# A change to a kernel

A Trainium2 kernel in Tile. Each change is traced through the code before it is run; then its result is given, and at the end why.

## The inputs

From the reference program:

~~~python
D_MODEL = 1024
BATCH = 1
SEQ = 256
DEPTH = 1
CHUNK = 64
Q_BLOCK = 128
EPS = 1e-6
DA_HEADS = 8
DA_HEAD_DIM = 64
DA_WIDTH = DA_HEADS * 2 * DA_HEAD_DIM
ROPE_THETA = 10000.0
ML_HEADS = 4
ML_WIDTH = D_MODEL
ML_HEAD_DIM = ML_WIDTH // ML_HEADS
CONV_WIDTH = 4
D_FF = 2816
FFN_RES = 0.5
N_MOD = 9
DEPTH_2 = 2
N_A_LAYERS = DEPTH_2 // 2
N_B_LAYERS = DEPTH_2 - N_A_LAYERS
A_HEADS = 8
A_HEAD_DIM = 128
A_WIDTH = A_HEADS * A_HEAD_DIM
A_CONV = 4
A_CHUNK = 64
B_HEADS = 16
B_GROUPS = 2
B_HPG = B_HEADS // B_GROUPS
B_HEAD_DIM = 64
B_WIDTH = B_HEADS * B_HEAD_DIM
N_BRANCH = 3
L_CMP = 32
CMP_STRIDE = 16
CMP_HIDDEN = 256
L_SLC = 64
N_SEL = 16
WINDOW = 512
Q_BLOCK_2 = 64
NUM_BUCKETS = 32
MAX_DISTANCE = 128
NEG_INF = -1e30
SEL_BOOST = 1e9
_drawn_inputs = setup_inputs
def setup_inputs(seed=0):
    out = dict(first_inputs(seed))
    for name, value in second_inputs(seed + 1).items():
        if name != "x":
            out[name + "_2"] = value
    return out
def setup_inputs(seed=0):
    import zlib
    import numpy as np
    out = dict(_drawn_inputs(seed))
    spreads = {}
    factors = {'lambda_q1': 8.0,
     'lambda_q2': 2.896,
     'g_subln': 4.116,
     'conv_b': 7.572,
     'ml_skip': 7.213,
     'g_mlnorm': 6.043,
     'g_ff2': 2.91,
     'rel_bias_2': 5.956,
     'ada_b_2': 3.386,
     'norm_g_2': 8.0,
     'a_onorm_g_2': 8.0,
     'kv_norm_g_2': 8.0,
     'cmp_pos_k_2': 8.0,
     'cmp_pos_v_2': 8.0,
     'cmp_k_w1_2': 4.665,
     'cmp_k_w2_2': 4.783,
     'final_g_2': 2.9}
    for name, (base, spread) in spreads.items():
        noise = np.random.default_rng([zlib.crc32(name.encode()), seed]).standard_normal(out[name].shape)
        drawn = base * np.exp(spread * noise) if base else spread * noise
        out[name] = __import__('jax').numpy.asarray(drawn.astype(out[name].dtype))
    for name, factor in factors.items():
        out[name] = (out[name] * factor).astype(out[name].dtype)
    return out
~~~

## The kernel

This version passes the check below. Parts that the changes do not touch are left out, as marked.

~~~python
import math
from contextlib import ExitStack, contextmanager, nullcontext
import numpy as np
import concourse.bass as bass
import concourse.tile as tile
from concourse import mybir
from concourse._compat import with_exitstack
F32 = mybir.dt.float32
F32R = mybir.dt.float32r
AF = mybir.ActivationFunctionType
OP = mybir.AluOpType
AX = mybir.AxisListType.X
P = 128
T = 256
D = 1024
# ... lines 16 to 21 stand in the diff
    return np.asarray(v).reshape(-1, P).T
def _stream(w):
    w = np.asarray(w)
    k, n = w.shape[0] // P, w.shape[1] // P
    if k == KD:
# ... lines 27 to 52 left out
def _constants():
# ... lines 54 to 58 left out
    cos, sin = np.cos(ang).astype(np.float32), np.sin(ang).astype(np.float32)
    c["cos"] = np.tile(cos, (4, 1))
# ... lines 61 to 111 left out
def pack(inp):
# ... lines 113 to 117 left out
    for s in "12":
        wg = g[f"w{s}_gate"][0].reshape(D, KF, P)
        wu = g[f"w{s}_up"][0].reshape(D, KF, P)
        gu = np.stack([wg, wu], 2).reshape(D, 2 * FF)
# ... lines 122 to 153 left out
    kv = g["kv_w_2"].reshape(D, 6, 2, 64)
# ... lines 155 to 195 left out
def tile_kernel(ctx: ExitStack, tc: tile.TileContext, a, stages=ALL, dbg=None):
    nc = tc.nc
    dbg = dbg or {}
    cp = ctx.enter_context(tc.tile_pool(name="const", bufs=1))
    wp = ctx.enter_context(tc.tile_pool(name="weights", bufs=2))
    kp = ctx.enter_context(tc.tile_pool(name="work", bufs=2))
    pp = ctx.enter_context(tc.tile_pool(name="psum", bufs=1, space=bass.MemoryType.PSUM))
    up = ctx.enter_context(tc.tile_pool(name="u", bufs=1))
    early = ctx.enter_context(ExitStack())
    ap = early.enter_context(tc.tile_pool(name="ada", bufs=1))
    def big(sp, name, dt=F32, n=KD, w=T, tag=None):
        return sp.tile([P, n, w], dt, name=name, tag=tag or name)
    def small(name, w=T, bufs=2, pool=None, tag=None):
        return (pool or kp).tile([P, w], F32, name=name, bufs=bufs, tag=tag or name)
    rings = {"mm": [0, 1, 2], "ss": [3], "sc": [4, 5], "ot": [6, 7]}
    turn = {}
    def bank(name, ring, shape=(P, 512)):
        i = turn[ring] = turn.get(ring, -1) + 1
        b = rings[ring][i % len(rings[ring])]
        return pp.tile(list(shape), F32, name=name, tag=f"b{b}", bufs=1)
    def mmbank(name="mm", tag="mm"):
        return bank(name, tag, (P, 2, T))
    def pbank(name, tag, bufs, shape=(P, 512)):
        return bank(name, tag, shape)
    vec = cp.tile([P, NVEC], F32, name="vec")
    def V(n, i=0, w=None):
        o, ww = VEC[n]
        return vec[:, o + i:o + i + (w or 1)]
    held = []
    held_sel = []
    pins = []
    norm = []
    last = {}
# ... lines 229 to 233 left out
    def C(n):
        o, w = CST[n]
        t, o0 = next((t_, l_) for l_, r_, t_ in reversed(held) if l_ <= o < r_)
        return t[:, o - o0:o - o0 + w]
# ... lines 238 to 250 left out
    gw = cp.tile([P, 16], F32, name="gw")
# ... lines 252 to 254 left out
    def mod(i, k=0, w=1):
        return mods[:, 8 * i + k:8 * i + k + w]
    def dv(n, k=0, w=1):
        return der[:, DER[n] + k:DER[n] + k + w]
    ada_jobs = [8 * m + k for k in range(8) for m in (1, 0)] + [8 * m + k for m in ADA_ORDER for k in range(8)]
    ada_at = [0]
    ada_rate = [1.0, 0.0]
    RAW = 5
    WH = 5
    WL = 4
    ZLOW = 2000
    pool_on = [False]
# ... lines 267 to 271 left out
        src = a["cs"][len(csrc):len(csrc) + 1]
# ... lines 273 to 281 left out
        ps = [bank("pc1", "ot") for _ in range(2)]
# ... lines 283 to 289 left out
    def ada_load():
# ... lines 291 to 303 left out
        raw = ap.tile([P, D], F32, name="araw", bufs=2)
        last["araw"] = nc.sync.dma_start(raw, a["wada2"][i - 72] if l else a["wada"][i])
        pend.append((i, l, raw))
    def ada_step():
        if not pend:
            ada_load()
        i, l, raw = pend.pop(0)
        nc.vector.scalar_tensor_tensor(raw, raw, 0.5 if l else 1.0, crow[l], op0=OP.mult, op1=OP.mult, accum_out=mods[:, i:i + 1])
        m, k = divmod(i, 8)
        bias = lambda k, w: V("ada_b_2", i // 8 * 8 - 72 + k, w) if l else V("b_ada", i // 8 * 8 + k, w)
        ks, w = 0, 8
# ... lines 315 to 330 left out
    def ada_until(n):
        while ada_at[0] - len(pend) < n:
            ada_step()
# ... lines 334 to 351 left out
    def wblock(src, half=None, behind=()):
        n = src.shape[-1]
        out = []
        pinned = bool(pins)
        for o in range(0, n, 8 * P):
            if half is not None and o != half * 8 * P:
                continue
            raw = wp.tile([P, 8 * P], F32, name="raw", tag="raw", bufs=RAW)
            with after(*behind):
                nc.sync.dma_start(raw, src[:, o:o + 8 * P])
            wh = wp.tile([P, 8 * P], F32R, name="wh", tag="wh", bufs=WH)
            wl = wp.tile([P, 8 * P], F32R, name="wl", tag="wl", bufs=WL)
            pin = after(*(pins.pop(0) if pins else ()))
            with pin:
                copy = last["wh" if not o else "wh2"] = nc.scalar.copy(wh, raw)
                eng = nc.gpsimd if o and pool_on[0] else nc.vector
                split = eng.tensor_tensor(wl, raw, wh.bitcast(F32), op=OP.subtract)
            out.append((wh, wl))
        ada_low(copy, last["u7D"] if pinned and "u7D" in last else split)
        return out
    def mm3(out, w, o, x, k, start, stop):
        wh, wl = w
        xh, xl = x
        nc.tensor.matmul(out, wh[:, o:o + P], xh[k], start=start, stop=False, skip_group_check=True)
        nc.tensor.matmul(out, wh[:, o:o + P], xl[k], start=False, stop=False, skip_group_check=True)
        last["PE"] = nc.tensor.matmul(out, wl[:, o:o + P], xh[k], start=False, stop=stop, skip_group_check=True)
    def gemm(src, nblk, x, consumer, kt=KD, tag="mm", order=None, alone=None):
        if kt == KD:
            order = order or list(range(KD))
            for b in range(nblk):
                wb = wblock(src[b])
# ... lines 383 to 395 left out
        ps = None
# ... lines 397 to 409 left out
    def gemm_x(src, nblk, x, consumer):
        xh, xl = x
        for j in range(nblk // 2):
            ps = [mmbank().rearrange("p a b -> p (a b)") for _ in range(2)]
            for b in range(2):
                for hf, (wh, wl) in enumerate(wblock(src[2 * j + b])):
                    for kk in range(2):
                        k = 4 * b + 2 * hf + kk
                        for i, (x_, w_) in enumerate(((xh, wh), (xh, wl), (xl, wh))):
                            for t in range(2):
                                nc.tensor.matmul(ps[t], x_[k][:, t * P:(t + 1) * P], w_[:, kk * 512:(kk + 1) * 512],
                                                 start=(k == 0 and i == 0), stop=(k == KD - 1 and i == 2),
                                                 skip_group_check=True)
            for t in range(2):
                consumer(j, t, ps[t])
    def col_rstd(ss_cols, n, scale):
        r = small("rcol", 16)
        nc.scalar.activation(r[:, :n], ss_cols, AF.Sqrt, bias=epsc, scale=scale)
        r2 = small("rcol2", 16)
        nc.vector.reciprocal(r2[:, :n], r[:, :n])
# ... lines 430 to 436 stand in the diff
            last["rmsA"] = nc.scalar.activation(r[:, 2 * j:2 * j + 2],
                                                ps[:, :2 * n].rearrange("p (t j) -> p t j", j=n)[:, :, j], AF.Sqrt,
                                                bias=eps2 if j else epsc, scale=1.0 / D)
        last["rmsD"] = nc.vector.reciprocal(r[:, :2 * n], r[:, :2 * n])
        pins[:] = ready or [(), (), (), ("u1A", "u1D")]
        pb = pbank("psb", ring, 1)
        bcast_cols(pb, r, (2 * n - 2, 2 * n - 1))
        return pb[:, :T], r
    def first_norm(sp, silu):
        sq = big(sp, "sq0")
        for i in range(0, KD, 2):
            act = nc.scalar.activation(sq[:, i:i + 2], h[:, i:i + 2], AF.Square)
            if i:
                nc.vector.tensor_add(sq[:, 0:2], sq[:, 0:2], sq[:, i:i + 2])
        last["fold"] = nc.vector.tensor_add(sq[:, 0], sq[:, 0], sq[:, 1])
        with tc.issue_after(act.ins):
            silu()
        ps = pbank("pss", "ss", 1)
# ... lines 455 to 469 stand in the diff
            for j in reversed(range(n)):
                w = weights(k) if j else 1.0
                if k:
                    nc.vector.scalar_tensor_tensor(acc[j], sq, w, acc[j], op0=OP.mult, op1=OP.add)
                else:
                    nc.vector.tensor_scalar(acc[j], sq, w, None, op0=OP.mult)
        def close(ready=None):
            ps = pbank("pss", ring, 1)
# ... lines 478 to 511 stand in the diff
        for k in range(KD):
            part(k)
        return u
    def resid(gate):
        def one(n, ps):
            nc.vector.scalar_tensor_tensor(h[:, n], ps, gate(n), h[:, n], op0=OP.mult, op1=OP.add)
            norm[0][0](n)
        def two(n, ps):
            for j in range(2):
                nc.vector.scalar_tensor_tensor(h[:, n + j], ps[:, j], gate(n + j), h[:, n + j], op0=OP.mult,
                                               op1=OP.add)
            for j in range(2):
                norm[0][0](n + j)
        return {"consumer": two, "alone": one}
    def spreader(pool, name, n):
        m = 32 + n
        r16 = pool.tile([m, T], F32R, name=name)
        if n % 32:
            nc.scalar.activation(r16, ones[0:m], AF.Copy, scale=0.0)
# ... lines 531 to 533 left out
        def spread(ps, i):
            return nc.tensor.matmul(ps, held_sel[-1][0:m, i:i + 1].to_broadcast([m, P]), r16, start=True, stop=True)
        return fill, spread
    def selector(pool):
# ... lines 538 to 545 stand in the diff
            for e in engines:
                if e in last:
                    st_.enter_context(tc.issue_after(last[e].ins))
            yield
# ... lines 550 to 560 stand in the diff
        gh = [big(sp, f"gh{i}", F32R, n=(8, 8, 6)[i]) for i in range(3)]
        gl = [big(sp, f"gl{i}", F32R, n=(8, 8, 6)[i]) for i in range(3)]
        ghk = [gh[k // 8][:, k % 8] for k in range(KF)]
        glk = [gl[k // 8][:, k % 8] for k in range(KF)]
        def consume(n, ps):
            f = n // 2
            s = small("fs", bufs=2, pool=sp)
            nc.scalar.activation(s, ps[:, 0], AF.Silu)
            g32 = small("fg", bufs=2, pool=sp)
            nc.vector.tensor_mul(g32, ps[:, 1], s)
            nc.scalar.copy(ghk[f], g32)
            nc.vector.tensor_sub(glk[f], g32, ghk[f].bitcast(F32))
        if head is not None:
# ... lines 574 to 576 left out
            pss = [bank("mm", r, (P, 2, T)) for r in ("mm", "mm", "mm", "sc", "sc", "ot", "ot", "ss")]
            for k in range(KD):
# ... lines 579 to 583 left out
                if not k:
                    pins[:] = [("u0T",), ("u0T",)]
                    with after("u0A"):
                        nc.scalar.copy(rb_, rb)
                wb = wblock(head[k], behind=("araw",))
                for b in range(8):
                    for n in range(2):
                        mm3(pss[b][:, n], wb[b // 4], (2 * (b % 4) + n) * P, u, k, k == 0 and n == 0, k == KD - 1)
                    if k == KD - 1:
                        consume(2 * b, pss[b])
# ... lines 594 to 610 stand in the diff
            nc.sync.dma_start(lam4, bass.AP(tensor=a["lam4"].tensor, offset=a["lam4"].offset,
                                            ap=[[0, P], [64, 4], [1, 64]]))
# ... lines 613 to 633 left out
        def cons_xm(n, ps):
            s2 = slice(n, n + 2)
            nc.scalar.copy(xmh[:, s2], ps)
            nc.vector.tensor_sub(xml[:, s2], ps, xmh[:, s2].bitcast(F32))
            for j in range(2):
                i = n + j
                cv = small("cv", pool=wk, bufs=3, tag="t1")
                nc.scalar.activation(cv, ps[:, j], AF.Identity, bias=V("conv_b", i), scale=V("conv_w", 24 + i))
                for s in (1, 2, 3):
                    nc.vector.scalar_tensor_tensor(cv[:, s:], ps[:, j, :T - s], V("conv_w", 8 * (3 - s) + i),
                                                   cv[:, s:], op0=OP.mult, op1=OP.add)
                nc.scalar.activation(xc[:, i], cv, AF.Silu)
            nc.scalar.copy(xch[:, s2], xc[:, s2])
            nc.vector.tensor_sub(xcl[:, s2], xc[:, s2], xch[:, s2].bitcast(F32))
        qr = [sp.tile([P, T], F32, name=f"qr{i}", tag=f"ya{i}") for i in range(8)]
        kr = [sp.tile([P, T], F32, name=f"kr{i}", tag=f"yb{i}") for i in range(8)]
        def cons_rope(n, ps, dst, scale):
            raw = wk.tile([P, 2, T], F32, name="rraw", bufs=4, tag="t2a")
            nc.scalar.activation(raw, ps, AF.Copy, scale=scale)
            sw = wk.tile([P, 2, T], F32, name="rsw", bufs=3, tag="t2b")
# ... lines 654 to 667 stand in the diff
        rings["mm"] = [0, 1, 2]
        ml = {}
        for typ, nm, tag in ((2, "v", "xm"), (0, "q", "xmh"), (1, "k", "xml")):
            x_ = (tiles(xmh), tiles(xml)) if nm == "v" else (tiles(xch), tiles(xcl))
            d_ = big(sp, "m" + nm, tag=tag)
            ml[nm] = d_
            w = wblock(a["wml"][typ])
            for hd in range(4):
                ps = mmbank()
# ... lines 677 to 692 left out
        r0, r1, r2 = (rows[:, i] for i in range(3))
# ... lines 694 to 696 left out
        nc.scalar.activation(r2, r2, AF.Exp, scale=-1.0)
        nc.scalar.activation(r2, r2, AF.Ln, bias=1.0)
# ... lines 699 to 703 left out
        nc.scalar.activation(r2, r2, AF.Exp, scale=-1.0)
# ... lines 705 to 731 left out
        for hd in range(4):
            pb = pbank("mpb", "ot", 2)
# ... lines 734 to 757 left out
        dn = sp.tile([P, 3, 8], F32, name="dn")
# ... lines 759 to 766 left out
        for hd in range(4):
# ... lines 768 to 776 left out
            sq = msqs[:, hd]
# ... lines 778 to 800 left out
        def attend(hd):
            e = E2[:, hd % 2]
            st_ = small("dst", w=12, pool=wk)
            for m in range(2):
# ... lines 805 to 808 left out
                for i, (t, o, ext) in enumerate(((0, 0, P), (1, P, T))):
                    j = 2 * i + m
                    x_ = e[:, m, o:o + ext]
# ... lines 812 to 822 left out
            pt = pbank("dpt", "ot", 2)
# ... lines 824 to 834 left out
            sq = sp.tile([P, T], F32, name=f"dsq{hd}", tag=f"yb{hd}")
# ... lines 836 to 851 left out
        def mlstm_out(hd):
            pb = pbank("mpb2", "ot", 2)
            spread1(pb[:, :T], hd)
            y = wk.tile([P, 2, T], F32, name="my", bufs=4, tag="t2a")
            for e in range(2):
                i = 2 * hd + e
                nc.vector.scalar_tensor_tensor(y[:, e], hcell[:, i], V("g_mlnorm", i), pb[:, :T], op0=OP.mult,
                                               op1=OP.mult)
                nc.vector.scalar_tensor_tensor(y[:, e], xc[:, i], V("ml_skip", i), y[:, e], op0=OP.mult, op1=OP.add)
            nc.vector.scalar_tensor_tensor(y, tho[:, 2 * hd:2 * hd + 2], 1.0, y, op0=OP.add, op1=OP.mult)
            s2 = slice(2 * hd, 2 * hd + 2)
            nc.scalar.copy(yhb[:, s2], y)
            nc.vector.tensor_sub(ylb[:, s2], y, yhb[:, s2].bitcast(F32))
        ada_rate[0] = 1.5
        for hd in range(8):
            attend(hd)
            if hd % 2:
                gate(tho, 0, hd // 2)
                if hd > 2:
                    mlstm_out(hd // 2 - 1)
        for b in range(4):
            gate(tha, 1, b)
            if b == 0:
                mlstm_out(3)
                srow = small("srow", pool=wk, bufs=3, tag="t1")
# ... lines 877 to 884 left out
            for hd in (2 * b, 2 * b + 1):
                pb = pbank("dpb", "ot", 2)
                spread2(pb[:, :T], hd)
                y = small("dy", pool=wk, bufs=3, tag="t1")
                nc.vector.scalar_tensor_tensor(y, o32[hd], gsub, pb[:, :T], op0=OP.mult, op1=OP.mult)
                yh = sp.tile([P, T], F32R, name=f"yah{hd}", tag=f"yb{hd}")
                nc.scalar.copy(yh, y)
                nc.vector.tensor_sub(yal[hd], y, yh.bitcast(F32))
                yah.append(yh)
        rings["sc"] = [4, 5]
        show("ya", yah[0].bitcast(F32))
        for b in range(4):
            gate(thb, 2, b)
        rings["mm"] = [0, 1, 2]
        ada_rate[0] = 0.7
        mh = big(sp, "mgh", F32R, tag="xm")
        mlo = big(sp, "mgl", F32R, tag="tho")
        hold = {}
        def cons_a(n, ps):
            t_ = wk.tile([P, 2, T], F32, name="mga", bufs=4, tag="t2a")
            nc.vector.scalar_tensor_tensor(t_, tha[:, n:n + 2], 1.0, ps, op0=OP.add, op1=OP.mult)
            hold[n] = t_
        def cons_b(n, ps):
            t_ = wk.tile([P, 2, T], F32, name="mgb", bufs=3, tag="t2b")
            nc.vector.scalar_tensor_tensor(t_, thb[:, n:n + 2], 1.0, ps, op0=OP.add, op1=OP.mult)
            nc.vector.scalar_tensor_tensor(t_, t_, 0.5, hold[n], op0=OP.mult, op1=OP.add)
            nc.scalar.copy(mh[:, n:n + 2], t_)
            nc.vector.tensor_sub(mlo[:, n:n + 2], t_, mh[:, n:n + 2].bitcast(F32))
# ... lines 913 to 933 stand in the diff
        pqk = pbank("pqk", "ss", 1, (P, 2, T))
        sqs = []
        def cons_qkv(n, ps):
            hd = n // 2
            if hd < 8:
                src = (hd, 8 + hd)
                dst = [q8[:, hd], k8[:, hd]]
            else:
                src = (n, n + 1)
                dst = [vv[n - 16], vv[n - 15]]
            cv = wk.tile([P, 2, T], F32, name="cv", bufs=2)
            cw = lambda i: cwh[:, i:i + 1]
            for j in range(2):
                i = src[j]
                nc.scalar.activation(cv[:, j], ps[:, j], AF.Copy, scale=cw(72 + i))
                for s in (1, 2, 3):
                    nc.vector.scalar_tensor_tensor(cv[:, j, s:], ps[:, j, :T - s], cw(24 * (3 - s) + i),
                                                   cv[:, j, s:], op0=OP.mult, op1=OP.add)
            th = wk.tile([P, 2, T], F32, name="th", bufs=4)
            nc.scalar.activation(th, cv, AF.Tanh)
            for j in range(2):
                nc.vector.scalar_tensor_tensor(dst[j], th[:, j], 1.0, cv[:, j], op0=OP.add, op1=OP.mult)
            if hd < 8:
                for j in range(2):
                    nc.scalar.activation(th[:, j], dst[j], AF.Square)
                    sqs.append(th[:, j])
                if hd % 2:
                    g, i = divmod(hd // 2, 2)
                    for o in range(4):
                        nc.tensor.matmul(pqk[32 * o:32 * o + 32, g], onehot[:, i], sqs[o], start=i == 0, stop=i == 1,
                                         skip_group_check=True)
# ... lines 965 to 971 stand in the diff
            mm3(ps[:, 0], w[0], k * P, u, k, k == 0, k == KD - 1)
        with tc.high_priority(-100):
            rows = sp.tile([8, 2, T], F32, name="drow")
            e1 = wk.tile([8, T], F32, name="drow1", tag="X", bufs=2)
            x_ = sp.tile([8, T], F32, name="drow2")
# ... lines 977 to 1011 left out
        def key_norms(g):
# ... lines 1013 to 1016 left out
            pss = pbank("pqs", "sc", 2, (P, 2, 2, 4))
# ... lines 1018 to 1054 left out
        def tokens(hd):
            if hd == 0:
                nc.scalar.activation(sk, sk, AF.Sqrt)
            pv = pbank("pv", "sc", 2, (P, 3, P))
# ... lines 1059 to 1093 left out
        def qkv_block(b):
            gemm(a["wqkv"][b:b + 1], 1, u, lambda n, ps: cons_qkv(2 * b, ps))
        qkv_block(3)
        rings["mm"] = [0, 1, 2]
        key_norms(0)
        for i in range(4):
            qkv_block(4 + i)
            prep(i)
        blocks(0)
# ... lines 1103 to 1111 stand in the diff
        prep(7)
# ... lines 1113 to 1121 stand in the diff
        TU = [wk.tile([P, 2, 2, P], F32, name=f"TU{i}") for i in range(8)]
        for g in range(2):
            hs = range(4 * g, 4 * g + 4)
# ... lines 1125 to 1138 stand in the diff
                for c_ in range(2):
                    (nc.gpsimd if c_ else nc.vector).tensor_mul(TU[hd][:, c_].rearrange("p t (a b) -> p t a b", a=8),
                                         TC[:, :, 8 * g + 4 * c_ + hd % 4, None, :].to_broadcast([P, 2, 8, 16]),
                                         bd16[:, None].to_broadcast([P, 2, 8, 16]))
            for lev in (16, 32):
                for hd in hs:
                    tu = TU[hd]
                    pP = pbank("pP", "sc", 2, (P, 2, P))
# ... lines 1147 to 1153 left out
                    last["tu"] = nc.vector.tensor_sub(tu[:, :, 0], tu[:, :, 0], pT)
# ... lines 1155 to 1159 left out
            lo, hi = slice(0, 64), slice(64, P)
            for hd in hs:
                tu = TU[hd]
# ... lines 1163 to 1190 left out
        yh = big(sp, "yh", F32R, tag="k8")
        yl = big(sp, "yl", F32R, tag="vv")
# ... lines 1193 to 1196 left out
        def finish(g):
            rows_ = wk.tile([P, T], F32, name="orow", tag="X", bufs=2)
            nc.scalar.copy(rows_, pso[:, g])
            pc = pbank("poq", "sc", 2, (P, 2, 4))
# ... lines 1201 to 1212 left out
            for o, n in ((0, 1), (1, 1), (2, 2)) if g == 0 else ((0, 2), (2, 2)):
                hd = 4 * g + o
                pb = pbank("dpb", "sc", 2, (P, 2, T))
# ... lines 1216 to 1225 left out
        for hd in range(8):
# ... lines 1227 to 1232 left out
            sq = TU[hd][:, 1].rearrange("p a b -> p (a b)")
            nc.scalar.activation(sq, po[:, :T], AF.Square)
            o32.append(o)
            if hd % 4 == 3:
                with after("sp0"):
                    for i in range(4):
# ... lines 1239 to 1245 stand in the diff
    dCB = dq.tile([P, 512], F32, name="dCB")
    def biases(sp):
        rel = sp.tile([P, 64], F32, name="rel")
# ... lines 1249 to 1257 left out
        pb = bank("pbias", "sc")
# ... lines 1259 to 1265 left out
        for t in range(2):
            pb = bank("pbias", "sc", (P, 16, 16))
# ... lines 1268 to 1273 left out
        nc.vector.tensor_mul(gw[:, 0:8], V("g_final", 0, 8), dv("A4", 0, 8))
        nc.vector.tensor_mul(gw[:, 8:16], V("g_final", 0, 8), V("g_final", 0, 8))
        nc.vector.tensor_scalar(gw[:, 8:16], gw[:, 8:16], EPS, None, op0=OP.add)
        nc.vector.tensor_scalar(cwh, V("a_conv_w_2", 0, 96), 0.5, None, op0=OP.mult)
        held.pop()
        yield
    def nsa(st):
        sp = st.enter_context(tc.tile_pool(name="nsa", bufs=1))
# ... lines 1282 to 1324 stand in the diff
            nc.scalar.activation(Qn[:, n:n + 2], ps, AF.Copy, scale=-0.125)
            for o in range(2):
                r, l = slice(64 * o, 64 * o + 64), slice(64 - 64 * o, P - 64 * o)
                hs = slice(2 * n + o, 2 * n + o + 3, 2)
                nc.scalar.copy(Q[r, hs], Qn[r, n:n + 2])
                nc.vector.tensor_sub(Q[l, hs], Qn[r, n:n + 2], Q[r, hs].bitcast(F32))
        cw2 = sp.tile([P, 2, 2, 64], F32, name="cw2")
        nc.sync.dma_start(cw2, a["cw2"])
        kc = sp.tile([P, 2, 2, 16], F32, name="kc")
# ... lines 1334 to 1336 left out
        for typ in range(2):
            bl = wk.tile([P, 16, 32], F32, name="blk", tag="nL1", bufs=3)
            nc.gpsimd.memset(bl[:, :, 30:], 0.0)
            for g in range(2):
                base = XK[:, typ, g]
                src = bass.AP(tensor=base.tensor, offset=base.offset, ap=[list(base.ap[0]), [2, 16], [16, 15]])
# ... lines 1343 to 1347 left out
        def compress(typ, half):
# ... lines 1349 to 1351 left out
            for b in (2 * half, 2 * half + 1):
                raw = wp.tile([P, 8 * P], F32, name="raw", tag="raw", bufs=RAW)
# ... lines 1354 to 1361 left out
            pt = bank("pht", "ot", (P, 2, 30))
# ... lines 1363 to 1400 left out
        def gates():
# ... lines 1402 to 1408 left out
            pt = bank("pgt", "sc", (P, 2, 48))
# ... lines 1410 to 1412 left out
        def zpair(b):
            z_ = wk.tile([P, 2, T], F32, name="zs", bufs=3)
            def put(n, ps):
                th = wk.tile([P, 2, T], F32, name="zth", tag="w2", bufs=3)
                nc.scalar.activation(th, ps, AF.Tanh, scale=0.5)
                nc.vector.scalar_tensor_tensor(z_, th, 1.0, ps, op0=OP.add, op1=OP.mult)
            gemm(a["wbz"][b:b + 1], 1, u, put)
            return z_
        for i in range(4):
            queries(i)
# ... lines 1423 to 1430 stand in the diff
            nc.scalar.dma_start(TB[16 * i:16 * i + 16], bass.AP(tensor=d2a.tensor, offset=d2a.offset + 127 - 16 * i,
                                                                ap=[[383, 16], [16 * 384, 16], [1, T]]))
        Y = sp.tile([P, 8, T], F32, name="Y")
# ... lines 1434 to 1442 stand in the diff
            nc.vector.tensor_reduce(cs[:, 0], L, AX, OP.max)
            nc.vector.tensor_sub(L, L, b3(cs[:, 0], 16))
            nc.scalar.activation(L, L, AF.Exp)
            nc.vector.tensor_mul(L, L, C("cok")[:, None, 16 * t:16 * t + 16].to_broadcast([P, 16, 16]))
            nc.vector.tensor_reduce(cs[:, 1], L, AX, OP.add)
# ... lines 1448 to 1454 left out
        for t in range(2):
            pt = bank("pct", "sc")
# ... lines 1457 to 1460 left out
        for b in range(4):
            if b:
                z0.append(zpair(b))
            pc = bank("poc", "ot", (P, 2, T))
            for i in range(2):
                p = 2 * b + i
                nc.tensor.matmul(pc[:, i], VB[p // 4][:, 2 * (p % 4):2 * (p % 4) + 2].rearrange("p a b -> p (a b)"),
                                 EcT[:, p // 4], start=True, stop=True)
            nc.vector.tensor_mul(Y[:, 2 * b:2 * b + 2], pc, z0[b])
        rings["mm"] = [0, 1]
# ... lines 1471 to 1492 stand in the diff
            for p_, t, ext in ((0, 1, T), (1, 0, P)):
                for j, k_ in enumerate((KH, KL)):
                    last["qk"] = nc.tensor.matmul(ps[p_], Q[:, hd, t * P:(t + 1) * P], k_[:, g, :, :ext], start=j == 0,
# ... lines 1496 to 1513 left out
            for br in range(2):
                pt = bank("pt", "pt", (P, 384))
# ... lines 1516 to 1544 left out
        open_norm(ring="av")
# ... lines 1546 to 1548 left out
        rb, _ = rms()
# ... lines 1550 to 1553 left out
    first_silu = first_row()
    for i in range(0, KD, 2):
# ... lines 1556 to 1558 left out
    nc.vector.scalar_tensor_tensor(gb, V("b_ada", 8, 8), 1.0, V("g_ff1", 0, 8), op0=OP.add, op1=OP.mult)
    constants(cp, "ident", "ident")
# ... lines 1561 to 1567 stand in the diff
        with ExitStack() as st:
            mix(st)
        show("h2", h)
# ... lines 1571 to 1578 stand in the diff
        if "ffn2" not in stages:
            with tc.tile_pool(name="bias_", bufs=1) as bp:
                list(biases(bp))
# ... lines 1582 to 1588 stand in the diff
            nsa(st)
    else:
# ... lines 1591 to 1604 left out
~~~

## The check

Each version is built for the chip and then run in the instruction-level simulator with its race detector on. The run must end, and the outputs must be finite and agree with the reference within bounds. A version can fail by a data race, a semaphore race, a deadlock, NaN or inf, wrong values, a read of memory that it has not written, or a refusal by the build. The simulator fills memory that was never written with NaN and refuses most reads of bytes that still belong to an earlier tile. Tile gives a tile its slot at its first write; tiles of one tag take their slots in the order in which the code first writes them, while other ready work may be reordered; a deadlock over slots is found when the kernel is built.

## Change 1, to the kernel above

~~~diff
--- before.py
+++ after.py
@@ -16,6 +16,7 @@
 KD = D // P
 FF = 2816
 KF = FF // P
+TX = T + 2
 NEG = -1e30
 EPS = 1e-6
 def _colvec(v):
@@ -430,7 +431,7 @@
         return r2
     def bcast_cols(ps, r, idx, dst0=0):
         for j, c_ in enumerate(idx):
-            nc.tensor.matmul(ps[:, dst0 + j * P:dst0 + (j + 1) * P], r[:, c_:c_ + 1].to_broadcast([P, P]),
+            last["psb"] = nc.tensor.matmul(ps[:, dst0 + j * P:dst0 + (j + 1) * P], r[:, c_:c_ + 1].to_broadcast([P, P]),
                              C("ident"), start=True, stop=True)
     def roots(ps, r, n, ring, ready):
         for j in range(n):
@@ -455,15 +456,21 @@
         for t in range(2):
             nc.tensor.matmul(ps[:, t:t + 1], sq[:, 0, t * P:(t + 1) * P], ones[:, 0:1], start=True, stop=True)
         return roots(ps, small("rmsr", w=8), 1, "ss", [()])
-    def open_norm(weights=None, ring="ss"):
+    def open_norm(weights=None, ring="ss", A=None):
         n = 1 if weights is None else 2
         r = small("rmsr", w=8)
         acc = [small("sqa") for _ in range(n)]
+        raw = A and [big(up, "u" + e, F32R, w=TX) for e in "hl"]
         def add(k):
-            sq = small("sq", tag="nt")
+            sq = small("sq", tag="nt", bufs=NT)
             last["sq"] = nc.scalar.activation(sq, h[:, k], AF.Square)
-            if k == KD - 3:
+            if k == SQ:
                 nc.scalar.activation(r[:, 7:8], sq[:, 0:1], AF.Sqrt)
+            if A:
+                hi = raw[0][:, k, :T]
+                nc.scalar.activation(hi, h[:, k], AF.Copy, scale=A(k))
+                nc.vector.scalar_tensor_tensor(raw[1][:, k, :T], h[:, k], A(k), hi.bitcast(F32), op0=OP.mult,
+                                               op1=OP.subtract)
             if k == KD - 1:
                 acc.append(sq)
                 return
@@ -478,34 +485,71 @@
             cols = [(n * t + j, t, j) for j in reversed(range(n)) for t in range(2)]
             for x, lastly in ((acc, False), ([acc[n]] * n, True)):
                 for o, t, j in cols:
-                    nc.tensor.matmul(ps[:, o:o + 1], x[j][:, t * P:(t + 1) * P],
+                    last["pss"] = nc.tensor.matmul(ps[:, o:o + 1], x[j][:, t * P:(t + 1) * P],
                                      weights(KD - 1) if lastly and j else ones[:, 0:1],
                                      start=not lastly and o == cols[0][0], stop=lastly and o == cols[-1][0],
                                      skip_group_check=True)
             return roots(ps, r, n, ring, ready)
-        norm.append((add, close))
+        norm.append((add, close, raw))
     def rms(*args):
+        return norm.pop()[1](*args)
+    def raw_block(src, x, S=None, tag="sc", behind={}):
+        if S is not None:
+            s3, zero = S[:, :, None], 0.0
+            for x_, op in ((x[0], nc.scalar.copy), (x[1], lambda o, i: nc.vector.tensor_sub(o, i, x[0][:, :, T:T + 1].bitcast(F32)))):
+                op(x_[:, :, T:T + 1], s3)
+                nc.scalar.activation(x_[:, :, T + 1:TX], s3, AF.Copy, scale=0.0)
+        rate, ada_rate[:] = ada_rate[:], [0.0, 0.0]
+        wb = wblock(src)
+        ada_rate[:] = rate
+        w = T if S is None else TX
+        if S is None:
+            p = mmbank(tag=tag)
+            ps = [p[:, 0], p[:, 1]]
+        else:
+            ps = [bank("raw", tag)[:, :w] for _ in range(2)]
+        for k in range(KD):
+            for n in range(2):
+                with after(*behind.get(k, ())):
+                    mm3(ps[n], wb[k // 4], (2 * (k % 4) + n) * P, (tiles(x[0], w), tiles(x[1], w)), k,
+                        k == 0 and (n == 0 or S is not None), k == KD - 1)
+        return ps
+    K1, K2 = 2, 4
+    NPINS = [(), (), (), ("u1A", "u1D")]
+    POOLK = (2, 4, 6)
+    NT = 2
+    SQ = KD - 3
+    PO = [bool(int(c)) for c in "011111"]
+    PINS = [(), ("u1A", "u1D"), ("u3A", "u3D")]
+    def open_stage(src, A, S, Sv, x0, weights=None, ring="ss"):
         if not norm:
-            open_norm()
+            open_norm(weights, A=A)
             for k in range(KD):
                 norm[0][0](k)
-        return norm.pop()[1](*args)
-    def norm_parts(hh, rb, A, S, name="u", pool=None):
-        uh = big(pool or up, name + "h", F32R)
-        ul = big(pool or up, name + "l", F32R)
+        raw = norm[0][2]
+        rb, r = rms([()])
+        rbs = small("rbs", tag="sqa")
+        nc.scalar.copy(rbs, rb)
+        ps = raw_block(src, raw, Sv, behind={K1: ("pss",), K2: ("psb",)})
+        pins[:] = PINS
+        u = norm_u(h, rbs, A, S, raw)
+        c = small("x0c", w=2, bufs=1)
+        for n in range(2):
+            nc.vector.tensor_copy(c[:, n:n + 1], ps[n][:, T:T + 1])
+            nc.vector.tensor_mul(x0[:, n], ps[n][:, :T], rbs)
+            nc.scalar.activation(x0[:, n], x0[:, n], AF.Identity, bias=c[:, n:n + 1])
+        return u, x0, r
+    def norm_parts(hh, rb, A, S, raw=None, name="u", pool=None):
+        uh, ul = raw or [big(pool or up, name + e, F32R, w=T if pool else TX) for e in "hl"]
         def part(k, between=lambda: None):
-            t = small("nt", tag="nt")
-            last[f"{name}{k}T"] = nc.vector.scalar_tensor_tensor(t, hh[:, k], A(k), rb(k) if callable(rb) else rb, op0=OP.mult,
+            t = small("nt", tag="nt", bufs=NT)
+            last[f"u{k}T"] = (nc.gpsimd if k in POOLK and raw else nc.vector).scalar_tensor_tensor(t, hh[:, k], A(k), rb(k) if callable(rb) else rb, op0=OP.mult,
                                            op1=OP.mult)
             between()
-            hi = uh[:, k].bitcast(F32)
-            if S is None:
-                act = nc.scalar.copy(uh[:, k], t)
-                dve = nc.vector.tensor_sub(ul[:, k], t, hi)
-            else:
-                act = nc.scalar.activation(uh[:, k], t, AF.Identity, bias=S(k))
-                dve = nc.vector.scalar_tensor_tensor(ul[:, k], t, S(k), hi, op0=OP.add, op1=OP.subtract)
-            last[f"{name}{k}A"], last[f"{name}{k}D"] = act, dve
+            hi = uh[:, k, :T]
+            act = nc.scalar.activation(hi, t, AF.Identity, bias=S(k))
+            dve = nc.vector.scalar_tensor_tensor(ul[:, k, :T], t, S(k), hi.bitcast(F32), op0=OP.add, op1=OP.subtract)
+            last[f"u{k}A"], last[f"u{k}D"] = act, dve
         return (tiles(uh), tiles(ul)), part
     def norm_u(*args, **kw):
         u, part = norm_parts(*args, **kw)
@@ -538,8 +582,8 @@
         t = pool.tile([40, 8], F32R, name="sel")
         nc.scalar.copy(t, C("sel8")[0:40])
         held_sel[:] = [t]
-    def tiles(x):
-        return [x[:, k] for k in range(x.shape[1])]
+    def tiles(x, w=T):
+        return [x[:, k, :w] for k in range(x.shape[1])]
     @contextmanager
     def after(*engines):
         with ExitStack() as st_:
@@ -550,11 +594,13 @@
     def show(name, ap):
         if name in dbg:
             nc.sync.dma_start(dbg[name], ap)
-    def ffn(st, gu, dn, A, S, G, extra=None, head=None, weights=None, silu=None):
+    def ffn(st, gu, dn, A, S, G, nxt, Sv=None, extra=None, head=None, weights=None, silu=None):
         ada_rate[0] = 1.0 if head is not None else 1.4
         sp = st.enter_context(tc.tile_pool(name="ffn", bufs=1))
-        rb, _ = rms() if head is None else first_norm(sp, silu)
-        u = norm_u(h, rb, A, S) if head is None else None
+        if head is None:
+            u, x0, _ = open_stage(gu[0], A, S, Sv, sp.tile([P, 2, T], F32, name="x0"))
+        else:
+            rb, _ = first_norm(sp, silu)
         if extra:
             extra = extra(sp)
             next(extra)
@@ -594,17 +640,21 @@
             ada_rate[0] = 1.0
             gemm(gu[8:], 14, u, lambda n, ps: consume(16 + n, ps))
         else:
-            gemm(gu, 22, u, consume)
+            consume(0, x0)
+            ada_rate[0] = 0.7
+            gemm(gu[1:4], 3, u, lambda n, ps: consume(2 + n, ps))
+            ada_rate[0] = 1.5
+            gemm(gu[4:], 18, u, lambda n, ps: consume(8 + n, ps))
         if extra:
             with after("PE", "u7D"):
                 next(extra)
-        open_norm(weights)
+        open_norm(weights, A=nxt)
         gemm(dn, 11, (ghk, glk), kt=KF, **resid(G))
     def mix(st):
         sp = st.enter_context(tc.tile_pool(name="mix", bufs=1))
         wk = st.enter_context(tc.tile_pool(name="mixw", bufs=1))
-        rb, _ = rms()
-        u = norm_u(h, rb, lambda k: dv("A2", k), lambda k: mod(3, k))
+        u, x0, _ = open_stage(a["wxm"][0], lambda k: dv("A2", k), lambda k: mod(3, k), mod(3, 0, 8),
+                              wk.tile([P, 2, T], F32, name="x0", tag="t2a", bufs=4))
         constants(sp, "cos", "sel8")
         with after("u7D", "u7A"):
             lam4 = sp.tile([P, 4, 64], F32, name="lam4")
@@ -654,14 +704,17 @@
             for b in range(4):
                 o = 32 * (b ^ 1)
                 nc.scalar.dma_start(sw[32 * b:32 * b + 32], raw[o:o + 32])
-            nc.vector.tensor_mul(raw, raw, C("cos")[:, None, :].to_broadcast([P, 2, T]))
-            nc.vector.tensor_mul(sw, sw, C("sin")[:, None, :].to_broadcast([P, 2, T]))
+            nc.gpsimd.tensor_mul(raw, raw, C("cos")[:, None, :].to_broadcast([P, 2, T]))
+            nc.gpsimd.tensor_mul(sw, sw, C("sin")[:, None, :].to_broadcast([P, 2, T]))
             for j in range(2):
                 nc.vector.tensor_add(dst[n + j], raw[:, j], sw[:, j])
         ada_rate[0] = 0.2
         rings["mm"] = [0, 1, 2, 4, 5, 6, 7]
         for b in range(4):
-            gemm(a["wxm"][b:b + 1], 1, u, lambda n, ps: cons_xm(2 * b, ps))
+            if b == 0:
+                cons_xm(0, x0)
+            else:
+                gemm(a["wxm"][b:b + 1], 1, u, lambda n, ps: cons_xm(2 * b, ps))
             gemm(a["wqa"][b:b + 1], 1, u, lambda n, ps: cons_rope(2 * b, ps, qr, -0.125))
             gemm(a["wka"][b:b + 1], 1, u, lambda n, ps: cons_rope(2 * b, ps, kr, 1.0))
         ada_rate[0] = 1.5
@@ -913,21 +966,18 @@
         for b in range(4):
             gemm(a["wpa"][b:b + 1], 1, (yah, yal), lambda n, ps, b=b: cons_a(2 * b, ps))
             gemm(a["wpb"][b:b + 1], 1, (ybh, ybl), lambda n, ps, b=b: cons_b(2 * b, ps))
-        open_norm()
+        ada_until(64)
+        open_norm(A=lambda k: dv("A3", k))
         gemm(a["wo"], 4, (tiles(mh), tiles(mlo)), **resid(lambda k: dv("G2", k)))
-    def delta(st, fin):
+    def delta(st):
         sp = st.enter_context(tc.tile_pool(name="delta", bufs=1))
         wk = st.enter_context(tc.tile_pool(name="deltaw", bufs=1))
         dp = st.enter_context(tc.tile_pool(name="deltad", bufs=1, space=bass.MemoryType.DRAM))
         NB = 4
         constants(sp, "mneg", "selqk")
         ident = C("ident")
-        if fin:
-            rb, r1 = rms()
-            u = norm_u(h, rb, lambda k: gw[:, k:k + 1], lambda k: mod(9, k))
-        else:
-            rb, _ = rms()
-            u = norm_u(h, rb, lambda k: dv("A4", k), lambda k: mod(9, k))
+        u, x0, r1 = open_stage(a["wqkv"][0], lambda k: gw[:, k:k + 1], lambda k: mod(9, k), mod(9, 0, 8),
+                               wk.tile([P, 2, T], F32, name="x0", tag="th", bufs=4), lambda k: gw[:, 8 + k:9 + k])
         q8 = big(sp, "q8")
         k8 = big(sp, "k8")
         vv = tiles(big(sp, "vv"))
@@ -965,7 +1015,8 @@
                     del sqs[:]
         pool_on[0] = True
         rings["mm"] = [0, 1, 2, 4, 5, 6, 7]
-        gemm(a["wqkv"][0:3], 3, u, cons_qkv)
+        cons_qkv(0, x0)
+        gemm(a["wqkv"][1:3], 2, u, lambda n, ps: cons_qkv(2 + n, ps))
         ps = mmbank()
         w = wblock(a["wba"][0])
         for k in range(KD):
@@ -1103,9 +1154,10 @@
         key_norms(1)
         pool_on[0] = False
         invert(0)
-        pool_on[0] = True
+        pool_on[0] = PO[0]
         zs = big(sp, "zs")
         qkv_block(8)
+        pool_on[0] = PO[1]
         prep(4)
         prep(5)
         prep(6)
@@ -1113,9 +1165,13 @@
         blocks(1)
         invert(1)
         qkv_block(9)
+        pool_on[0] = PO[2]
         qkv_block(10)
+        pool_on[0] = PO[3]
         qkv_block(11)
+        pool_on[0] = PO[4]
         gemm(a["wz"][0:1], 1, u, lambda n, ps: nc.scalar.copy(zs[:, 0 + n:2 + n], ps))
+        pool_on[0] = PO[5]
         gemm(a["wz"][1:2], 1, u, lambda n, ps: nc.scalar.copy(zs[:, 2 + n:4 + n], ps))
         gon = V("a_onorm_g_2")
         bd16 = C("bd16").rearrange("p (a b) -> p a b", a=8)
@@ -1125,14 +1181,13 @@
             if g == 1:
                 for hd in range(8):
                     tokens(hd)
-                if fin:
-                    pb = pbank("psx", "ss", 1)
-                    bcast_cols(pb, r1, (0, 1))
-                    for k in range(KD):
-                        with after("tu", "inv1"):
-                            nc.vector.scalar_tensor_tensor(h[:, k], h[:, k], V("g_final", k), pb[:, :T],
-                                                           op0=OP.mult, op1=OP.mult)
-                    show("x1", h)
+                pb = pbank("psx", "ss", 1)
+                bcast_cols(pb, r1, (0, 1))
+                for k in range(KD):
+                    with after("tu", "inv1"):
+                        nc.vector.scalar_tensor_tensor(h[:, k], h[:, k], V("g_final", k), pb[:, :T],
+                                                       op0=OP.mult, op1=OP.mult)
+                show("x1", h)
             if g == 1:
                 gemm(a["wz"][2:4], 2, u, lambda n, ps: nc.scalar.copy(zs[:, 4 + n:6 + n], ps), tag="ot")
             for hd in hs:
@@ -1239,7 +1294,7 @@
                         nc.tensor.matmul(pso[32 * i:32 * i + 32, hd // 4], ones[:, 0:32],
                                          TU[hd - 3 + i][:, 1].rearrange("p a b -> p (a b)"), start=True, stop=True)
                 finish(hd // 4)
-        open_norm()
+        open_norm(A=lambda k: V("kv_norm_g_2", k))
         gemm(a["wao"], 4, (tiles(yh), tiles(yl)), **resid(lambda k: mod(11, k)))
     dq = ctx.enter_context(tc.tile_pool(name="bias", bufs=1, space=bass.MemoryType.DRAM))
     dTB = dq.tile([16, 16, 384], F32, name="dTB")
@@ -1282,43 +1337,52 @@
         wk = st.enter_context(tc.tile_pool(name="nsaw", bufs=1))
         ident = C("ident")
         constants(sp, "cok", "sel30")
-        rb, _ = rms([(), (), (), ("s1A", "s1D")])
-        su = norm_u(h, rb, lambda k: V("kv_norm_g_2", k), None, name="s", pool=sp)
-        u = norm_u(h, rb, lambda k: dv("A5", k), lambda k: mod(12, k))
+        if not norm:
+            open_norm(A=lambda k: V("kv_norm_g_2", k))
+            for k in range(KD):
+                norm[0][0](k)
+        raw = norm[0][2]
+        rb, r1 = rms([()])
+        rbs = small("rbs", tag="sqa")
+        nc.scalar.copy(rbs, rb)
+        pkv = [raw_block(a["wkvk"][0], raw, tag="sc", behind={K1: ("pss",), K2: ("psb",)})]
+        pins[:] = NPINS
+        pkv.append(raw_block(a["wkvk"][1], raw, tag="ot"))
+        u = norm_u(h, rbs, lambda k: dv("A5", k), lambda k: mod(12, k), name="s", pool=sp)
         CB = sp.tile([P, 2, 16, 16], F32, name="CB")
         TB = sp.tile([P, 16, T], F32, name="TB")
         XK = sp.tile([P, 2, 2, T], F32, name="XK", tag="Y")
         KH = sp.tile([P, 2, 2, T], F32R, name="KH")
         KL = sp.tile([P, 2, 2, T], F32R, name="KL")
-        def cons_kv(n, ps):
-            if n == 0:
-                tmp = wk.tile([P, 2, T], F32, name="ktmp", tag="w2", bufs=3)
-                nc.scalar.copy(tmp, ps)
-                for g in range(2):
-                    nc.scalar.dma_start(XK[0:64, :, g], tmp[64 * g:64 * g + 64])
-                    nc.scalar.dma_start(XK[64:P, :, g, :T - 1], tmp[64 * g:64 * g + 64, :, 1:])
-            else:
-                for br in range(2):
-                    src = ps[64 * br:64 * br + 64]
-                    own = KH[64 * br:64 * br + 64, :, br]
-                    oth = slice(64 - 64 * br, P - 64 * br)
-                    nc.scalar.copy(own, src)
-                    nc.scalar.copy(KH[oth, :, br], own.bitcast(F32))
-                    nc.vector.tensor_sub(KL[64 * br:64 * br + 64, :, br], src, own.bitcast(F32))
-                    nc.vector.tensor_sub(KL[oth, :, br], src, own.bitcast(F32))
-        gemm(a["wkvk"], 2, su, cons_kv)
+        kv = []
+        for ps in pkv:
+            tmp = wk.tile([P, 2, T], F32, name="ktmp", tag="w2", bufs=3)
+            for n in range(2):
+                nc.vector.tensor_mul(tmp[:, n], ps[n], rbs)
+            kv.append(tmp)
+        for g in range(2):
+            nc.scalar.dma_start(XK[0:64, :, g], kv[0][64 * g:64 * g + 64])
+            nc.scalar.dma_start(XK[64:P, :, g, :T - 1], kv[0][64 * g:64 * g + 64, :, 1:])
+        for br in range(2):
+            r = slice(64 * br, 64 * br + 64)
+            src, own = kv[1][r], KH[r, :, br]
+            oth = slice(64 - 64 * br, P - 64 * br)
+            nc.scalar.copy(own, src)
+            nc.scalar.copy(KH[oth, :, br], src)
+            nc.vector.tensor_sub(KL[r, :, br], src, own.bitcast(F32))
+            nc.vector.tensor_sub(KL[oth, :, br], src, own.bitcast(F32))
         vtok = sp.tile([P, 2, T], F32, name="vtok")
         pv = [mmbank() for _ in range(2)]
         for hf, (wh, wl) in enumerate(wblock(a["wkvv"][0])):
             for kc in range(4):
                 k = 4 * hf + kc
-                for i, (x_, w_) in enumerate(((su[0], wh), (su[0], wl), (su[1], wh))):
+                for i, (x_, w_) in enumerate(((raw[0], wh), (raw[0], wl), (raw[1], wh))):
                     for t in range(2):
-                        nc.tensor.matmul(pv[t][:, 0], x_[k][:, t * P:(t + 1) * P], w_[:, kc * T:(kc + 1) * T],
+                        nc.tensor.matmul(pv[t][:, 0], x_[:, k, t * P:(t + 1) * P], w_[:, kc * T:(kc + 1) * T],
                                          start=(k == 0 and i == 0), stop=(k == KD - 1 and i == 2),
                                          skip_group_check=True)
         for t in range(2):
-            nc.scalar.copy(vtok[:, t], pv[t][:, 0])
+            nc.scalar.activation(vtok[:, t], pv[t][:, 0], AF.Copy, scale=r1[:, t:t + 1])
         Q = sp.tile([P, 16, T], F32R, name="Q")
         Qn = sp.tile([P, 8, T], F32, name="Qn")
         def cons_q(n, ps):
@@ -1423,8 +1487,16 @@
             compress(i // 2, i % 2)
             if i == 2:
                 expand(0)
+        pcs = []
+        def scores(t):
+            pc = bank("pcs", "ot", (P, 16, 16))
+            for i in range(8):
+                nc.tensor.matmul(pc[:, 2 * i:2 * i + 2], Qn[:, i, t * P:(t + 1) * P], kc[:, i // 4], start=True, stop=True)
+            pcs.append(pc)
+        scores(0)
         gates()
         expand(1)
+        scores(1)
         nc.scalar.dma_start(CB.rearrange("p a b c -> p (a b c)"), dCB)
         d2a = dTB[0, 0, 0:1]
         for i in range(8):
@@ -1434,9 +1506,7 @@
         b3 = lambda x, n: x[:, :, None].to_broadcast([P, x.shape[1], n])
         Ls = []
         for t in range(2):
-            pc = bank("pcs", "sc", (P, 16, 16))
-            for i in range(8):
-                nc.tensor.matmul(pc[:, 2 * i:2 * i + 2], Qn[:, i, t * P:(t + 1) * P], kc[:, i // 4], start=True, stop=True)
+            pc = pcs[t]
             L = wk.tile([P, 16, 16], F32, name="cL", bufs=2)
             cs = wk.tile([P, 4, 16], F32, name="cs", bufs=2)
             nc.vector.tensor_sub(L, CB[:, t], pc)
@@ -1471,22 +1541,27 @@
         rings["qk"] = [2, 3]
         rings["pt"] = [4, 5]
         rings["av"] = [6, 7]
-        yh = big(sp, "nyh", F32R, tag="sh")
-        yl = big(sp, "nyl", F32R, tag="sl")
+        yh = big(up, "uh", F32R, w=TX)[:, :, :T]
+        yl = big(up, "ul", F32R, w=TX)[:, :, :T]
         pw = {}
         hg = big(sp, "hg", tag="Q")
         def outputs(b, half):
             if half == 0:
                 pw[b] = mmbank()
             w = wblock(a["wbo"][b], half)[0]
-            for k in range(4 * half, 4 * half + 4):
-                for n in range(2):
-                    mm3(pw[b][:, n], w, (2 * (k % 4) + n) * P, (tiles(yh), tiles(yl)), k, k == 0 and n == 0, k == KD - 1)
-            if half:
-                resid(lambda k: mod(14, k))["consumer"](2 * b, pw[b])
-                for k in (2 * b, 2 * b + 1):
-                    hf = hg[:, k]
-                    nc.gpsimd.tensor_scalar(hf, h[:, k], V("final_g_2", k), None, op0=OP.mult)
+            ks = range(4 * half, 4 * half + 4)
+            for k, n in [(k, n) for k in ks for n in range(2)] if b < 3 or not half else [(k, n) for n in range(2) for k in ks]:
+                mm3(pw[b][:, n], w, (2 * (k % 4) + n) * P, (tiles(yh), tiles(yl)), k, k == 0 and n == 0, k == KD - 1)
+            if not half:
+                return
+            add = resid(lambda k: mod(14, k))
+            if b < 3:
+                add["consumer"](2 * b, pw[b])
+            for n in range(2):
+                k = 2 * b + n
+                if b == 3:
+                    add["alone"](k, pw[b][:, n])
+                nc.gpsimd.tensor_scalar(hg[:, k], h[:, k], V("final_g_2", k), None, op0=OP.mult)
         def maps(hd):
             g = hd // 8
             ps = [bank("qk", "qk", (P, 2, n)) for n in (T, P)]
@@ -1561,7 +1636,7 @@
     if "ffn1" in stages:
         with ExitStack() as st:
             ffn(st, a["wf1gu"], a["wf1d"], lambda k: dv("A1", k), lambda k: mod(0, k), lambda k: dv("G1", k),
-                head=a["wf1h"], silu=first_silu)
+                head=a["wf1h"], silu=first_silu, nxt=lambda k: dv("A2", k))
         show("h1", h)
     if "mix" in stages:
         ada_until(40)
@@ -1571,8 +1646,8 @@
     if "ffn2" in stages:
         ada_until(72)
         with ExitStack() as st:
-            ffn(st, a["wf2gu"], a["wf2d"], lambda k: dv("A3", k), lambda k: mod(6, k), lambda k: dv("G3", k), biases,
-                weights=(lambda k: gw[:, 8 + k:9 + k]) if "fin1" in stages else None)
+            ffn(st, a["wf2gu"], a["wf2d"], lambda k: dv("A3", k), lambda k: mod(6, k), lambda k: dv("G3", k), extra=biases,
+                weights=lambda k: gw[:, 8 + k:9 + k], nxt=lambda k: gw[:, k:k + 1], Sv=mod(6, 0, 8))
         show("h3", h)
     if "delta" in stages or "nsa" in stages:
         ada_until(120)
@@ -1582,7 +1657,7 @@
     early.close()
     if "delta" in stages:
         with ExitStack() as st:
-            delta(st, "fin1" in stages)
+            delta(st)
         show("x2", h)
     if "nsa" in stages:
         with ExitStack() as st:
~~~

### Trace

1. Hunks in order.
 - `TX = T + 2`: row width 258.
 - `bcast_cols` and `close` record `last["psb"]` and `last["pss"]`.
 - `open_norm` gains `A`: it allocates `uh`/`ul` in pool `up` (tags unchanged, width TX) and fills `A*h` as a high/low pair.
 - `raw_block` and `open_stage` are new: ring `sc` (banks 4, 5), tag `sqa` for `rbs`, and `x0c`.
 - `norm_parts` reuses `raw`; k = 2, 4, 6 go to GpSimd.
 - `tiles` takes a width.
 - `ffn`, `mix` and `delta` use `x0` for their first block.
 - The rope products move to GpSimd.
 - `pool_on` follows `PO`.
 - `nsa` computes keys and values from raw data, moves the score matmuls into `ot`, puts `yh`/`yl` in `up`, and reorders the last output block.

2. Algebra of `open_stage`. The old block gave W^T(A·h·r + S). The new one gives W^T(A·h) in columns 0..255 and W^T S in column 256, then `x0 = ps*rbs` followed by `Identity, bias=c`. The factor r depends on the token only, so it comes out of the contraction. `rbs` holds r in every partition, and `c` is per output row. The two agree.

3. Are columns 256 and 257 written before a 258-wide matmul reads them? The `op(x_[:, :, T:T+1], s3)` loop writes the high value, then S minus the high value. `activation(x_[:, :, T + 1:TX], s3, AF.Copy, scale=0.0)` writes zeros in both tiles. Columns 0..255 come from `add(k)` for k = 0..7, the `k == KD - 1` return standing after them. Closed.

4. PSUM flags. With S given, each n has its own bank (4 and 5) and `start` is true for k = 0 in each. The output is 258·4 = 1032 bytes, inside 2048. With S None, `mmbank` gives one bank and only n = 0 starts. That start clears the whole bank's bits, so n = 1 overwrites at its first matmul, as the Trainium skill (PSUM page) describes. Nothing between clears it again.

5. Ring and slot walk. `pss` and `psb` take bank 3. `rb` is read by `nc.scalar.copy(rbs, rb)`, then `pqk` can take bank 3. For n = 2, `acc[0]` and `acc[1]` fill both `sqa` slots, and `rbs` waits for `acc[1]`, whose last reader is a `pss` matmul. Does the PE hold that matmul behind something needing `rbs`? `behind` puts k = 2 after `pss` and k = 4 after `psb`; both are traced earlier and neither needs `raw_block`. No cycle. The eighth `sq` stays in one of two `nt` slots until `pss`, and the first `t` comes later.

6. Overwriting raw. `norm_u` writes `uh[:, k, :T]` into the tile the block-0 matmuls read. It is the same tile, traced later, so the write waits for the reads. The next `open_norm(A=...)` makes a new `uh` with bufs=1. In `ffn` it stands after the gate/up gemms, in `mix` before `wo`, in `delta` before `wao`; the printed readers of the old `u` all stand before. Closed.

7. Operands on GpSimd. `part` on k = 2, 4, 6 reads `h`, `A(k)` and `rbs`, and `rbs` is the SBUF copy. When `rb` may be in PSUM (`first_norm`), `raw` is None and Vector is taken. The rope products read `raw`, `sw` and the constants, all SBUF. The skill bars GpSimd only from PSUM here; it does not say whether the fused form is refused.

8. `pins`. `rms([()])` leaves one entry; `raw_block` pops it for its first half. Then `PINS` gives (), (u1A,u1D), (u3A,u3D), after which `norm_u` records those names before the next `wblock`. In `nsa`, `NPINS` has four entries: the second `raw_block` pops two, `wkvv` pops () and (u1A,u1D), by then refreshed by the `nsa` `norm_u`, since `part` records `u{k}` whatever `name` is. Closed.

9. `ffn` indices. `consume(0, x0)`, then `gu[1:4]` gives 2+n = 2, 4, 6, and `gu[4:]` gives 8..42. f runs 0..21, all of KF. In `delta`, block 0 is `cons_qkv(0)`, then 2 and 4; `qkv_block(3)` follows. `x0` takes one of four `th` slots, and `sqs` holds at most two others between odd heads. In `mix`, `x0` is one of four `t2a` slots, read by `cons_xm(0)` first.

10. Are the new early scales written? In `mix`, `ada_until(64)` stands before A3. `gw` is written in `biases` before the final `yield`, and `next(extra)` comes before `open_norm(weights, A=nxt)`. V needs no derivation. For `ffn1`, `nxt` reads A2 during the down gemm, while `ada_until(40)` still stands after it. Up to that gemm, 14 blocks at rate 1.0 come on top of the 16 jobs of modulations 0 and 1, near 30 if a step goes with each block, and the down gemm adds more before its first output. `ADA_ORDER`, `ada_low` and the derivation are left out, so this stays open, with a plausible margin.

11. Rates in `ffn2`. Before: 1.4·22 = 30.8. Now: 0, 0.7·3, 1.5·18 = 29.1. The base is 72 by `ada_until(72)`. The A4 needed in `biases` keeps almost the same count.

12. `nsa` keys and values. With no shift, k·r is `ps*rbs`. The value rows have tokens on partitions, so `scale=r1[:, t:t+1]` is the right factor; `r` column t is the root of token block t when n = 1. `KH[oth]` is rounded from the same `src`, so it equals `own`. The `KL` inputs share partitions r. `ktmp` has three slots and two are held. Column T-1 of the lower XK half was unwritten before too, and its reads, [2,16] by [16,15], reach 30+224 = 254 at most. Closed.

13. `scores`. `Qn` is complete after four `queries`; the typ 0 compress calls precede, but the `kc` writes are among left-out lines. Tile `pcs` 0 stays in an `ot` bank across `gates` and `expand(1)`. `gates` takes `sc`; the banks of `expand` are left out. Even if one waited for `pcs` 0, its reader `tensor_sub(L, CB[:, t], pc)` shows no dependence on `expand`.

14. `yh`/`yl` in `up` replace raw, whose last printed reads are the `wkvv` matmuls. `u` now lives under `sh`/`sl`, no longer shared with `yh`. In `outputs(3, 1)` the order becomes n outer with k 4..7; `start` is false throughout, the bits having been set in half 0. `add["alone"](6, pw[3][:, 0])` reads the bank that the n = 1 matmuls write. Tile keeps the bank-level order between PE and Vector, so no collision. `norm[0][0]` is called for 6 then 7.

15. Space. `up` grows by 2·8·2·4 = 128 bytes and `ffn` by 2 KiB for `x0`; the total cannot be formed.

16. Weighing. No fault follows from the printed lines. The riskiest new access is the 258-wide raw matmul over columns just filled, closed by the `x_[:, :, T + 1:TX]` zero fill and the column-T copy. The residual risks are the A2 timing in `ffn1` and the unseen writers of `kc`. The forecast is a pass.

Verdict before the run: it passes the check (chance of passing: 77 in 100).

### Result

The version was refused by the build.

~~~text
ValueError: I-2606: Engine Pool is invalid for TensorScalarPtr instruction. Must be DVE. A scalar_tensor_tensor runs only on the Vector engine (DVE), and the compiler refuses the program. Use nc.vector.scalar_tensor_tensor
  line 656, in mix: u, x0, _ = open_stage(a["wxm"][0], lambda k: dv("A2", k), lambda k: mod(3, k), mod(3, 0, 8),
  line 535, in open_stage: u = norm_u(h, rbs, A, S, raw)
  line 557, in norm_u: part(k)
  line 546, in part: last[f"u{k}T"] = (nc.gpsimd if k in POOLK and raw else nc.vector).scalar_tensor_tensor(t, hh[:, k], A(k), rb(k) if callable(rb) else rb, op0=OP.mult,
~~~

## Trying a fix

The build refuses a `scalar_tensor_tensor` issued on Pool; the form exists only on Vector. The traceback runs from line 656 in `mix` through `open_stage` (535) and `norm_u` (557) to line 546 in `part`. There the change picks `nc.gpsimd if k in POOLK and raw else nc.vector`. `open_stage` passes `raw`, so k = 0 and 1 stay on Vector and k = 2 is the first fused call on Pool. Step 7 left this legality open. Calls from `ffn2` and `delta` pass through the same line; no other printed Pool call is fused. A repair must form `(h*A)*rb` on Pool without the fused form. `POOLK = ()` would also build, but would give up the intended split. `nsa` already multiplies by a column with `nc.gpsimd.tensor_scalar`, and the rope uses `nc.gpsimd.tensor_mul`.

~~~diff
--- before.py
+++ after.py
@@ -544,6 +544,10 @@
         def part(k, between=lambda: None):
             t = small("nt", tag="nt", bufs=NT)
-            last[f"u{k}T"] = (nc.gpsimd if k in POOLK and raw else nc.vector).scalar_tensor_tensor(t, hh[:, k], A(k), rb(k) if callable(rb) else rb, op0=OP.mult,
-                                           op1=OP.mult)
+            rk = rb(k) if callable(rb) else rb
+            if k in POOLK and raw:
+                nc.gpsimd.tensor_scalar(t, hh[:, k], A(k), None, op0=OP.mult)
+                last[f"u{k}T"] = nc.gpsimd.tensor_mul(t, t, rk)
+            else:
+                last[f"u{k}T"] = nc.vector.scalar_tensor_tensor(t, hh[:, k], A(k), rk, op0=OP.mult, op1=OP.mult)
             between()
             hi = uh[:, k, :T]
~~~

Both Pool forms already stand in printed code, and every operand on that path is in SBUF, `rbs` included. The product keeps its order, and the in-place second instruction touches the same 128 partitions. No tile is added; nine fused calls become eighteen Pool instructions over three stages. The build stopped in `mix`, so `ffn2`, `delta` and `nsa` are untried: space, slots or the early A2 read may still fail. A pass is more likely than not. Chance of passing: 77 in 100.

The patched version passed the check.

The run confirms that Pool accepts `tensor_scalar` followed by `tensor_mul` here, and that `mix`, `ffn2`, `delta` and `nsa` then pass the check; the patched version was not run on a chip. The patch cures the fault and keeps the k = 2, 4, 6 split on Pool. It gives up the fused form there, with two Pool instructions in place of one. No other printed place needs mending.

## Why change 1 failed

The deciding rule comes from the build's message: the fused `scalar_tensor_tensor` belongs to the Vector engine alone, wherever its operands lie. Before the change, `part` issued it as `nc.vector.scalar_tensor_tensor` for every k, so no engine choice could go wrong. `ffn1` does not reach the fault, because with `head=a["wf1h"]` it goes through `first_norm`; that makes `mix` the first caller of `open_stage`.

On a chip. The build refuses this version, so no program exists and nothing reaches a chip.

The trace in hindsight. Step 7 went wrong by stopping at memory. It tested that `h`, `A(k)` and `rbs` lie in SBUF and left open whether Pool takes the fused form, yet step 16 dropped that question from the residual risks and forecast a pass at 77.

The printed code gave a hint, though no proof: every other printed `scalar_tensor_tensor` is on `nc.vector`, while the printed Pool compute calls are `tensor_mul`, `tensor_tensor`, `tensor_scalar` and `memset`. The new line was the only one to put the fused form on Pool, and that deserved to rank as the chief risk.

Step 16 named the 258-wide raw matmul as the riskiest access, and the A2 timing and the writers of `kc` as residual risks. The patch touches none of these, and the patched version passed with them as they were.

To carry over. When a change moves an existing instruction to another engine, check that the engine has that exact instruction as well as that its operands lie in memory the engine can reach.
